# A change to a kernel

A Trainium2 kernel in raw Bass. Each change is traced through the code before it is run; then its result is given, and at the end why.

## The inputs

From the reference program:

~~~python
D_MODEL = 1024
BATCH = 1
SEQ = 256
DEPTH = 2
N_A_LAYERS = DEPTH // 2
N_B_LAYERS = DEPTH - N_A_LAYERS
POOL_WINDOWS = (2, 4, 8, 16)
N_POOL_GROUPS = len(POOL_WINDOWS)
POOL_GROUP = D_MODEL // N_POOL_GROUPS
HEAD_DIM = 128
N_HEADS = D_MODEL // HEAD_DIM
MOBA_BLOCK = 256
MOBA_TOPK = 3
Q_CHUNK = 64
D_FF = ((8 * D_MODEL // 3 + 255) // 256) * 256
ROPE_THETA = 10000.0
EPS = 1e-6
N_SUBLAYERS = 3
N_MOD = 3 * N_SUBLAYERS
MACARON_WEIGHT = 0.5
DEPTH_2 = 1
CHUNK = 64
Q_BLOCK = 128
SSM_WIDTH = 1024
SSM_GROUP = 16
SSM_GROUPS = SSM_WIDTH // SSM_GROUP
SSM_STATE = 64
DT_MIN = 1e-3
DT_MAX = 1e-1
MLA_HEADS = 16
QK_NOPE = 64
QK_ROPE = 32
V_HEAD = 64
Q_LORA = 256
KV_LORA = 256
MLA_WIDTH = MLA_HEADS * V_HEAD
ROPE_BASE = 10000.0
IN_SPLITS = (SSM_WIDTH, SSM_WIDTH, Q_LORA, KV_LORA, QK_ROPE, MLA_WIDTH, D_MODEL, D_MODEL)
IN_WIDTH = sum(IN_SPLITS)
_drawn_inputs = setup_inputs
def setup_inputs(seed=0):
    out = dict(first_inputs(seed))
    for name, value in second_inputs(seed + 1).items():
        if name != "x":
            out[name + "_2"] = value
    return out
def setup_inputs(seed=0):
    import zlib
    import numpy as np
    out = dict(_drawn_inputs(seed))
    spreads = {}
    factors = {'kv_norm': 5.585,
     'k_norm': 8.0,
     'q_norm': 8.0,
     'b_ada_2': 5.838,
     'g_pre_2': 8.0,
     'ssm_log_dt_2': 31.88,
     'ssm_a_re_2': 64.0,
     'ssm_a_im_2': 24.328,
     'ssm_b_re_2': 36.48,
     'ssm_b_im_2': 36.208,
     'ssm_c_re_2': 35.024,
     'ssm_c_im_2': 37.456,
     'b_glu_2': 64.0,
     'g_q_norm_2': 8.0,
     'g_kv_norm_2': 8.0,
     'g_post_2': 64.0}
    for name, (base, spread) in spreads.items():
        noise = np.random.default_rng([zlib.crc32(name.encode()), seed]).standard_normal(out[name].shape)
        drawn = base * np.exp(spread * noise) if base else spread * noise
        out[name] = __import__('jax').numpy.asarray(drawn.astype(out[name].dtype))
    for name, factor in factors.items():
        out[name] = (out[name] * factor).astype(out[name].dtype)
    return out
~~~

## The kernel

This version passes the check below. Parts that the changes do not touch are left out, as marked.

~~~python
from contextlib import ExitStack
import numpy as np
import concourse.bass as bass
from concourse import mybir
F32 = mybir.dt.float32
F32R = mybir.dt.float32r
I32 = mybir.dt.int32
ALU = mybir.AluOpType
ACT = mybir.ActivationFunctionType
AX = mybir.AxisListType.X
P = 128
D = 1024
KT = D // P
T = 256
FFN_TILES = 22
# ... lines 16 to 18 left out
HEADS_2, QK_2, V_2 = 16, 96, 64
TWO_PI = 6.283185307179586
PHASES = [("ffn0", 66), ("pool", 2), ("ffn1", 66), ("kv", 16), ("ffn2", 66), ("q", 8), ("o", 8), ("ffn3", 66),
          ("lat", 4), ("kr", 1), ("u", 8), ("qup", 4), ("kvup", 4), ("zm", 8), ("glm", 8), ("brm", 8),
          ("zs", 8), ("gls", 8), ("glu", 16), ("brs", 8), ("out", 8)]
UNIT, N_UNITS = {}, 0
for _name, _n in PHASES:
    UNIT[_name] = N_UNITS
    N_UNITS += _n
FFN_BASE = [UNIT[f"ffn{f}"] for f in range(4)]
RING, LAND = 4, 4
GW = 512
# ... lines 31 to 38 stand in the diff
TILES = [("ffn0", 22, "d"), ("pool", 8, "d"), ("ffn1", 22, "d"), ("k", 8, "a"), ("ffn2", 22, "d"),
         ("ffn3", 22, "d"), ("lat", 4, "a"), ("kr", 1, "a"),
         ("u", 8, "a"), ("qup", 8, "a"), ("kvup", 12, "a"), ("att2+zm", 16, "x"), ("glm", 8, "a"),
         ("brm", 8, "d"), ("zs", 8, "a"), ("gls", 8, "a"), ("glu", 16, "y"), ("brs", 8, "d"), ("out", 8, "a")]
TILE, OWNER = {}, []
for _name, _n, _who in TILES:
    TILE[_name] = len(OWNER)
    OWNER += {"x": ["d", "a"], "y": ["a", "d"]}.get(_who, [_who] * 2) * (_n // 2) + [_who] * (_n % 2)
TILE_UNITS = {"pool": None, "k": ("kv", 0, 1), "qup": ("qup", 0, 2), "kvup": ("kvup", 0, 3)}
FINISHED, _parts = {}, 0
for _name, _n, _who in TILES:
    if _name.startswith("ffn"):
        continue
    _from = TILE_UNITS.get(_name, (_name, 0, 1))
    for _k in range(_n):
# ... lines 54 to 66 left out
for _name, _n in [("c", 8), ("c2", 8), ("logdt", 32), ("lr", 32), ("li", 32), ("bias", N_MOD), ("norm_g", 48),
                  ("pool_scale", 8), ("kv_norm", 8), ("k_norm", 1), ("q_norm", 1), ("g_pre", 8), ("ssm_d", 8),
                  ("b_glu", 16), ("g_q", 2), ("g_kv", 2), ("g_post", 8)]:
    VEC[_name] = NV
    NV += _n
CON, NC_ = {}, 0
for _name, _n in [("eps", 1), ("ident", 128), ("ones", 128), ("rot1", 128), ("rot2", 96), ("cos1", T), ("sin1", T),
                  ("mask", 2 * T), ("invf", 1), ("eye16", 16)]:
    CON[_name] = NC_
    NC_ += _n
# ... lines 77 to 79 left out
NCH = T // STEP
# ... lines 81 to 85 left out
GATES = [(_name, _n) for _name in ("glm", "brm", "zs", "gls") for _n in range(KT)]
# ... lines 87 to 94 left out
def build_program(nc, stream, gstream, vecs_d, cons_d, mask2_d, band_d, xin, pos_d, ssm_bw, ssm_bn, ssm_c, out):
    with ExitStack() as ctx:
        def sb(name, shape, dt=F32):
            return ctx.enter_context(nc.sbuf_tensor(name, shape, dt))
        def sem(name):
            return ctx.enter_context(nc.semaphore(name))
# ... lines 101 to 116 left out
        coef = sb("coef", [P, 9, 32])
        csil = sb("csil", [P, KT])
        eps_root = sb("eps_root", [P, 1])[:]
        att_s = sb("att_s", [P, 2, 16])
        q_r = sb("q_r", [P, 3, 2 * HEADS_1])
        att1_s = sb("att1_s", [P, 4, 2, 4])
        rope_tab = sb("rope_tab", [P, 4, T])
        arena = sb("arena", [P, 24064])
        def region_at(col, shape):
            v = arena[:, col:col + int(np.prod(shape))]
            names = "abcd"[:len(shape)]
            kw = {names[i]: shape[i] for i in range(1, len(shape))}
            return v.rearrange(f"p ({' '.join(names)}) -> p {' '.join(names)}", **kw) if kw else v
        def region(kb, shape):
            return region_at(kb * 256, shape)
# ... lines 132 to 137 stand in the diff
        v1 = region(48, [2, D])
        t_buf = region(56, [KT, T])
        qT = region(64, [HEADS_1, T])
        t_kv = region(64, [KT, T])
        band = region(44, [4, BAND + P])
        pool_z = region(64, [2, D])
        rope_sq, rope_kn, rope_t = region(56, [2, T]), region(58, [2, T]), region(60, [2, 2, T])
        sm1, pt1 = region(72, [4, 3 * P]), region(32, [2, 3 * P])
        q_sq, q_cos, q_sin = region(56, [4, T]), region(60, [2, T]), region(62, [2, T])
        uT = region(0, [KT, T])
        q2 = region(8, [HEADS_2, T])
        k2 = region(24, [HEADS_2, T])
        v2 = region(40, [2, D])
        ym, zm = region(8, [KT, 2, T])[:, :, 0], region(8, [KT, 2, T])[:, :, 1]
        lat_raw, lat_sq, lat_n = region(64, [4, T]), region(68, [4, T]), region(48, [4, T])
        kr_buf = region(72, [2, T])
        rope2 = rope_tab[0:QK_2, 0:2]
        ang = rope_tab[:, 2:4]
        pos_i, theta, tmp_a, tmp_b = (region(84, [4, T])[:, n] for n in range(4))
        ws2 = [(region(48, [4, T]), region(52, [2, 384])), (region(56, [4, T]), region(60, [2, 384]))]
        sig_t = region(72, [2, T])
        bw, a_rep = region(64, [KT, 2, 64]), region(68, [KT, 2, 64])
        wt, w_m = region(72, [STEP - 1, KT, 2, 64]), [region(84, [KT, 2, 64]), region(88, [KT, 2, 64])]
        c_raw, ca_m = region(52, [2, 32, 16]), [region(56, [2, 32, 16]), region(60, [2, 32, 16])]
        ca = region(74, [2, 32, LAGS, 16])
        bn, ksb = region(64, [2, 32, 32]), region(72, [KT, 64])
        u2, ba2, toep = region(0, [32, NCH]), region(24, [32, 2, 64]), region(64, [32, 64])
        ssm_v, ssm_m = region(56, [2, 512]), region(60, [2, 512])
        ssm_z = [region(8, [2, 8, NCH]), region(12, [2, 8, NCH])]
        rot_t = [[rope_tab[:, a:a + 2].rearrange("p a t -> p (a t)") for a in (0, 2)],
                 [cons[:, CON["cos1"] + a:CON["cos1"] + a + 2 * T] for a in (0, 2 * T)]]
        gel_pairs = region(24, [4, 2, 2 * T])
# ... lines 170 to 173 left out
        zs_t = region(40, [KT, T])
        mrg = region(48, [KT, T])
        gs_t = region(16, [KT, T])
        o_raw = region(8, [KT, T])
# ... lines 178 to 180 left out
        mods = ctx.enter_context(nc.psum_tensor("mods", [P, 512], F32))
        yT = [acc4[:, n // 2, (n % 2) * T:(n % 2 + 1) * T] for n in range(KT)]
        y_out = [nrm, mods]
# ... lines 184 to 197 left out
        g_done = sem("g_done")
        g_red = sem("g_red")
# ... lines 200 to 215 left out
        dve_s, act_s, pool_s = sem("dve_s"), sem("act_s"), sem("pool_s")
        csilu_done, ang_done, sin_done = sem("csilu_done"), sem("ang_done"), sem("sin_done")
        hcos_done = sem("hcos_done")
        hread_done, v_done = sem("hread_done"), sem("v_done")
        hsq_done, hs_done, hrt_done = sem("hsq_done"), sem("hs_done"), sem("hrt_done")
        kn_done, hrot_done, rope_done = sem("kn_done"), sem("hrot_done"), sem("rope_done")
        q_out, q_sqd, q_rotd, q_cosd = sem("q_out"), sem("q_sqd"), sem("q_rotd"), sem("q_cosd")
        q_sind, q_roped, q_sums, q_roots, q_scales = (sem("q_sind"), sem("q_roped"), sem("q_sums"), sem("q_roots"),
                                                      sem("q_scales"))
        sc1_done, masked1, shift1, exp1 = sem("sc1_done"), sem("masked1"), sem("shift1"), sem("exp1")
        prob1, probT1, probc1, av1, av1_lo = sem("prob1"), sem("probT1"), sem("probc1"), sem("av1"), sem("av1_lo")
        s_done, sm_done, mx_done, ex_done = sem("s_done"), sem("sm_done"), sem("mx_done"), sem("ex_done")
        pn_done, pt_done, pe_done = sem("pn_done"), sem("pt_done"), sem("pe_done")
        af_done, ah_done, al_done = sem("af_done"), sem("ah_done"), sem("al_done")
        lsq_done, lsum_done, lrt_done = sem("lsq_done"), sem("lsum_done"), sem("lrt_done")
        krot_done, kr_done, kb_done = sem("krot_done"), sem("kr_done"), sem("kb_done")
        qrot_done, qrope_done = sem("qrot_done"), sem("qrope_done")
        base_done = sem("base_done")
        tab_done = sem("tab_done")
        bu_done, bu_free, zz_done = sem("bu_done"), sem("bu_free"), sem("zz_done")
        y_done, gel_done, gv_done = sem("y_done"), sem("gel_done"), sem("gv_done")
        zm_done = sem("zm_done")
# ... lines 238 to 243 stand in the diff
        def wait_freed(eng, o):
            who, n = freed_count(o)
            eng.wait_ge(freed[who], n)
        def vec(name, a=0, n=1):
            return vecs[:, VEC[name] + a:VEC[name] + a + n]
        def con(name, n):
            return cons[:, CON[name]:CON[name] + n]
        ident, ones = con("ident", P), con("ones", P)
        cos1, sin1 = con("cos1", T), con("sin1", T)
        STAGE = [(M_LAYER[0], 8 + M_LAYER[0], ("norm_g", 0)), (24, 32, ("norm_g", 8)), (48, 56, ("norm_g", 16)),
                 (M_KV, M_KV + 8, ("kv_norm", 0)), (88, 96, ("norm_g", 24)), (112, 120, ("norm_g", 32)),
                 (136, 144, ("norm_g", 40)), (M_2, M_2 + 8, ("g_pre", 0))]
# ... lines 256 to 273 left out
        def products(pe, outs, pairs, start=True, stop=True, **kw):
            last = None
            for n, (lh, ll, rh, rl) in enumerate(pairs):
# ... lines 277 to 285 left out
        def _(sp):
            def g_load(b, i=0):
                if b >= 2:
                    sp.wait_ge(g_done, i * 2 + (b - 1))
                sp.dma_start(g_land[:, b % 2], gstream[i * 2 + b]).then_inc(g_landed[b % 2], 16)
# ... lines 291 to 293 left out
            n_first = CON["ones"] + P
# ... lines 295 to 306 left out
            for f in range(4):
# ... lines 308 to 315 left out
                for reps, vector in SEGMENTS[f]:
# ... lines 317 to 324 left out
                    if f == 3 and vector == "silu":
# ... lines 326 to 408 left out
                sp.wait_ge(gel_stored, 128 * (k + 1))
                sp.dma_start(gel_pairs[:, k, 1].rearrange("p (f t) -> p f t", f=2),
                             g_dram[2 * k:2 * k + 2].rearrange("f c t -> c f t")).then_inc(gel_in, 16)
            for u in range(u, N_UNITS):
                load_unit(sp, u, u % LAND)
            for k in range(KT):
                sp.wait_ge(fin_done, k + 1)
                sp.dma_start(out[:, k], x[:, k]).then_inc(out_st, 16)
            sp.wait_ge(out_st, 16 * KT)
        @block.tensor
        def _(pe):
            def reduce_block(b, i=0):
# ... lines 421 to 427 stand in the diff
                    pe.wait_ge(rt_done, n)
                for k in range(KT):
# ... lines 430 to 435 stand in the diff
                for k in range(KT):
                    if split_sem is not None:
                        pe.wait_ge(split_sem, before + k + 1)
                    pair = (*w_tile(u, k * n_out, n_out), hi[:, k], lo[:, k])
                    m = products(pe, tiles[0:n_out, o % 2, 0:T], [pair], start=(k == 0), stop=(k == KT - 1))
                m.then_inc(used, 1)
            def first_units(u, outs, hi, lo, before, one_bank=False):
                for c in range(2):
                    pe.wait_ge(lo_done, u + c + 1)
                    for k in range(KT):
                        if c == 0:
                            pe.wait_ge(xh_done, before + k + 1)
# ... lines 448 to 495 left out
            def ffn(f, stage, hi=x_hi, lo=x_lo):
# ... lines 497 to 499 left out
                first_units(base, [tiles[:, 0, 0:T], tiles[:, 0, T:2 * T]], hi, lo, KT * stage, one_bank=True)
# ... lines 501 to 503 left out
                if f == 2:
                    pe.wait_ge(v_done, 2)
                out_unit(f, 0, o_unit(base, 0), 0, 0)
                if G_FIRST[f]:
                    reduce_block(b)
                    b += 1
                j0 = 2
                for reps, vector in SEGMENTS[f]:
                    with pe.Fori(0, reps) as i:
                        for m in range(4):
                            j = j0 + m
                            u = g_unit(base, j)
# ... lines 516 to 522 stand in the diff
                    b += 2 * reps if vector else 0
                out_unit(f, FFN_TILES - 1, o_unit(base, FFN_TILES - 1), 0, 0)
            def head_sum(n):
                if n % 4 == 1:
                    pe.wait_ge(hrt_done, n)
                elif n:
                    pe.wait_ge(hread_done, n - 1 if n % 4 else n)
                pe.wait_ge(hsq_done, n + 1)
                nc.tensor.matmul(nrm[:], ones, rope_sq, start=True, stop=True).then_inc(hs_done, 1)
            def head_rot(n):
                pe.wait_ge(hrt_done, min(n + 2, 4 * (n // 4) + 4))
                if n % 4 == 3:
# ... lines 535 to 543 left out
            def attention(n0, groups, tile, qq, kk, vv, parts, vdim, ws, ready, beside=None):
# ... lines 545 to 556 left out
                for g in range(groups):
# ... lines 558 to 562 left out
                    for h in range(2):
                        for qt, kt in ((0, 0), (1, 0), (1, 1)):
                            col = T + 0 if kt else qt * P
                            m = nc.tensor.transpose(acc4[:, 2 + h, col:col + P], sm[:, 2 * h + qt, kt * P:(kt + 1) * P],
# ... lines 567 to 578 left out
                        nc.tensor.matmul(dst, vv[:, 0, head * vdim:(head + 1) * vdim], pt[:, h, 0:T],
                                         start=True, stop=False)
                        m = nc.tensor.matmul(dst[:, P:T], vv[:, 1, head * vdim:(head + 1) * vdim], pt[:, h, T:T + P],
                                             start=False, stop=True)
                    m.then_inc(part_done, 1)
                    if beside:
                        beside(g)
            pe.wait_ge(one_in, 16)
            reduce_block(0)
            reduce_block(1)
            sum_squares(0)
            for b in range(2, G_PRE):
# ... lines 591 to 596 stand in the diff
                for g in range(2):
                    k0 = 4 * q + 2 * g
                    pe.wait_ge(xl_done, KT * 1 + k0 + 2)
                    for tt in range(2):
                        rows = [(x_hi[:, k0 + k, tt * P:(tt + 1) * P], x_lo[:, k0 + k, tt * P:(tt + 1) * P],
                                 w_hi[:, u % RING, (2 * g + k) * 256:(2 * g + k + 1) * 256],
                                 w_lo[:, u % RING, (2 * g + k) * 256:(2 * g + k + 1) * 256]) for k in range(2)]
                        m = products(pe, acc4[:, 2 * tt + q, g * 256:(g + 1) * 256], rows)
                m.then_inc(used, 1)
            pe.wait_ge(band_in, 16)
            for n in range(KT):
                o, g = TILE["pool"] + n, n // 2
                wait_bank(pe, o)
                pe.wait_ge(pz_done, 2 * (n // 4) + 2)
                nc.tensor.matmul(tiles[:, o % 2, 0:BAND], pool_z[:, 0, n * P:(n + 1) * P], band[:, g, 0:BAND],
                                 start=True, stop=False, skip_group_check=True)
                m = nc.tensor.matmul(tiles[:, o % 2, P:T], pool_z[:, 1, n * P:(n + 1) * P], band[:, g, BAND:],
                                     start=False, stop=True, skip_group_check=True)
                m.then_inc(part_done, 1)
                if n == 3:
                    reduce_block(G_POOL)
# ... lines 618 to 623 stand in the diff
                    column_unit(UNIT["kv"] + h, TILE["k"] + h, x_hi, x_lo)
                head_steps(0, h)
            for k in range(KT):
                u = UNIT["kv"] + 8 + k
                pe.wait_ge(lo_done, u + 1)
                for tt in range(2):
                    rows = (x_hi[:, k, tt * P:(tt + 1) * P], x_lo[:, k, tt * P:(tt + 1) * P])
                    for c in range(2):
                        m = products(pe, acc4[:, 2 * tt + c], [(*rows, *w_tile(u, c * 512, 512))], start=(k == 0),
                                     stop=(k == KT - 1))
                m.then_inc(used, 1)
                head_steps(0, 8 + k)
            pe.wait_ge(base_done, 1)
            pe.wait_ge(hread_done, 4)
            for r, s in ((0, 18), (1, 11)):
                m = nc.tensor.transpose(nrm[0:32, r * P:(r + 1) * P], ssm_s[:, s], ident)
# ... lines 640 to 645 stand in the diff
                    pe.wait_ge(q_sind, h - 3)
                pe.wait_ge(lo_done, u + 1)
                m = products(pe, qacc[h], [(*w_tile(u, k * P, P), x_hi[:, k], x_lo[:, k]) for k in range(KT)])
                m.then_inc(used, 1)
            def q_rot(h):
                pe.wait_ge(q_out, h + 1)
                pe.wait_ge(q_sqd, h + 1)
                nc.tensor.matmul(qacc[h], con("rot1", P), qT[:, h], start=True, stop=True).then_inc(q_rotd, 1)
            def q_sum(half):
                pe.wait_ge(q_sqd, 4 * half + 4)
                for h in range(4):
                    for qt in range(2):
                        c = 3 * P + 8 * half + 2 * h + qt
                        m = nc.tensor.matmul(nrm[:, c:c + 1], q_sq[:, h, qt * P:(qt + 1) * P], ones[:, 0:1], start=True,
# ... lines 660 to 675 left out
            def values1(h):
# ... lines 677 to 679 left out
                nc.tensor.matmul(mods[:, 0:T], v1[:, 0, h * P:(h + 1) * P], pt1[:, h % 2, 0:T], start=True, stop=False)
                nc.tensor.matmul(mods[:, P:T], v1[:, 1, h * P:(h + 1) * P], pt1[:, h % 2, T:3 * P], start=False,
# ... lines 682 to 709 left out
            scores1(2)
            q_rot(7)
            pe.wait_ge(probc1, 1)
            q_sum(1)
            values1(0)
            for h in range(1, HEADS_1):
                turn1(h) if h > 1 else (pe.wait_ge(q_roots, 2), turn1(h))
                if h + 2 < HEADS_1:
                    scores1(h + 2)
                o_rows(h - 1)
                values1(h)
            o_rows(HEADS_1 - 1)
# ... lines 722 to 727 stand in the diff
            column_unit(UNIT["kr"], TILE["kr"], x_hi, x_lo, n_out=QK_2)
            for n in range(2):
                column_unit(UNIT["u"] + n, TILE["u"] + n, x_hi, x_lo)
            for q in range(2):
                for k in range(2):
                    pe.wait_ge(lsq_done, 2 * q + k + 1)
                    m = nc.tensor.matmul(nrm[:, q * T:(q + 1) * T], ones, lat_sq[:, 2 * q + k], start=(k == 0),
                                         stop=(k == 1))
            m.then_inc(lsum_done, 1)
            wait_freed(pe, TILE["kr"])
            nc.tensor.matmul(acc4[0:QK_2, 2, 0:T], rot2, kr_buf[0:QK_2, 0], start=True,
                             stop=True).then_inc(krot_done, 1)
# ... lines 740 to 797 left out
            def state_in(f):
# ... lines 799 to 803 left out
                for jj in range(4):
                    for r in range(2):
                        for g in range(2):
                            rows, c = slice(64 * g, 64 * g + 64), r * T + jj * NCH
                            m = nc.tensor.matmul(acc4[rows, f % 4, c:c + NCH], ba2[rows, 4 * f + jj, r],
                                                 u2[rows, 4 * f + jj], start=True, stop=True)
                m.then_inc(bu_done, 1)
            def state_out(f):
# ... lines 812 to 818 left out
                for jj in range(4):
                    j, jz = 4 * f + jj, 4 * (f % 2) + jj
                    for g in range(2):
                        rows = slice(64 * g, 64 * g + 64)
                        dst = y_out[f % 2][rows, jj * NCH:(jj + 1) * NCH]
                        nc.tensor.matmul(dst, toep[rows, j], u2[rows, j], start=True, stop=False)
                        for r in range(2):
                            m = nc.tensor.matmul(dst, ca[rows, r, j, 1:].rearrange("p a b -> p (a b)"), z[rows, r, jz],
                                                 start=False, stop=(r == 1))
                m.then_inc(y_done, 1)
            for i, (nm, n) in enumerate(GATES):
# ... lines 830 to 847 left out
        def _(act):
            chain = [0]
            def link(ins):
                chain[0] += 1
                ins.then_inc(act_s, 1)
                act.wait_ge(act_s, chain[0])
# ... lines 854 to 856 left out
            def squares(n, ready, last_unit=None, beside=None):
# ... lines 858 to 864 left out
                nc.scalar.activation(rx, nrm[:, 0:T], ACT.Sqrt, bias=con("eps", 1), scale=1.0 / D).then_inc(rt_done, 1)
# ... lines 866 to 869 left out
            def norm_hi(stage):
                for k in range(KT):
                    norm_hi_tile(stage, k, t_buf, x_hi)
            def norm_hi_tile(stage, k, t, hi):
                act.wait_ge(t_done, KT * stage + k + 1)
                nc.scalar.activation(hi[:, k], t[:, k], ACT.Identity,
                                     bias=coef[:, stage, 8 + k:9 + k]).then_inc(xh_done, 1)
# ... lines 877 to 883 left out
            def ffn(f, pre):
# ... lines 885 to 890 left out
                for reps, _ in SEGMENTS[f]:
# ... lines 892 to 904 left out
            def head_root(n):
# ... lines 906 to 908 left out
                nc.scalar.activation(rh[:], nrm[:], ACT.Sqrt, bias=con("eps", 1),
# ... lines 910 to 921 left out
            def exps(n, g, ws, scale):
                sm, pt = ws[g % 2]
                act.wait_ge(mx_done, n + 1)
                for r in range(4):
                    nc.scalar.activation(sm[:, r], sm[:, r], ACT.Exp, bias=att_s[:, g % 2, 4 + r:5 + r], scale=scale,
# ... lines 927 to 934 left out
            nc.scalar.activation(csil[:], vec("c", 0, 8), ACT.Silu).then_inc(csilu_done, 1)
            link(nc.scalar.activation(ssm_s[:, 0], vec("logdt", 0, 32), ACT.Exp))
# ... lines 937 to 979 left out
            def q_evacuate(h):
                act.wait_ge(used, UNIT["q"] + h + 1)
                nc.scalar.activation(qT[:, h], qacc[h], ACT.Identity, scale=vec("q_norm")).then_inc(q_out, 1)
# ... lines 983 to 985 left out
            def q_root(half):
                act.wait_ge(q_sums, half + 1)
                c = 3 * P + 8 * half
                nc.scalar.activation(q_r[:, 0, 8 * half:8 * half + 8], nrm[:, c:c + 8], ACT.Sqrt, bias=con("eps", 1),
                                     scale=1.0 / HEAD_DIM).then_inc(q_roots, 1)
            def exp_head(h):
                act.wait_ge(shift1, h + 1)
                for qt, cols in ((0, slice(0, P)), (1, slice(P, 3 * P))):
                    nc.scalar.activation(sm1[:, h % 4, cols], sm1[:, h % 4, cols], ACT.Exp,
                                         bias=att1_s[:, 1, h % 2, qt:qt + 1], scale=q_r[:, 1, 2 * h + qt:2 * h + qt + 1],
# ... lines 996 to 1001 left out
            def out_hi(h):
                act.wait_ge(av1, h + 1)
                nc.scalar.copy(a_hi[:, h], mods[:, 0:T]).then_inc(ah_done, 1)
# ... lines 1005 to 1043 left out
            for n in range(KT):
# ... lines 1045 to 1047 left out
                if n == 1:
                    act.wait_ge(lsum_done, 1)
                    nc.scalar.activation(rh[:], nrm[:], ACT.Sqrt, bias=con("eps", 1),
# ... lines 1051 to 1095 left out
            for i, (nm, n) in enumerate(GATES):
# ... lines 1097 to 1111 left out
            for n in range(KT):
                if n >= 2:
                    act.wait_ge(gv_done, n - 1)
                evacuate(TILE["glu"] + 2 * n, tile_of("glu", 2 * n), sig_t[:, n % 2], ACT.Sigmoid,
                         bias=vec("b_glu", 8 + n))
# ... lines 1117 to 1121 left out
            nc.scalar.copy(x_hi[:, 7], gel_at(7)).then_inc(xh_done, 1)
            for n in range(KT):
                ahead()
                act.wait_ge(af_done, 12 + n + 1)
                nc.scalar.copy(a_hi[:, n], mrg[:, n]).then_inc(ah_done, 1)
            for n in range(KT):
                evacuate(TILE["out"] + n, tile_of("out", n), o_raw[:, n])
                ahead()
                wait_freed(act, TILE["out"] + n)
                nc.scalar.square(t_buf[:, n], o_raw[:, n]).then_inc(sq_done, 1)
            act.wait_ge(nrm_done, 8)
            nc.scalar.activation(rx, nrm[:, 0:T], ACT.Sqrt, bias=con("eps", 1), scale=1.0 / D).then_inc(rt_done, 1)
# ... lines 1134 to 1140 stand in the diff
                ins.then_inc(dve_s, 1)
# ... lines 1142 to 1152 stand in the diff
                    V.scalar_tensor_tensor(out=acc, in0=rows, scalar=cv, in1=acc, op0=ALU.mult,
                                           op1=ALU.add).then_inc(g_done if k == 7 else g_step, 1)
            def g_block(b):
                for k in range(8):
                    g_part(b, k, "silu")
            def hidden(f, j, i, per):
                base, nd = FFN_BASE[f], OWNER[:TILE[f"ffn{f}"]].count("d")
                J = FFN_TILES * f + j
                dve.wait_ge(silu_done, i * per + (J + 1))
                V.tensor_tensor(hid[:, j % 2], silu_b[:, j % 2], tiles[:, j % 2, T:2 * T],
                                ALU.mult).then_inc(freed["d"], 1)
                dve.wait_ge(freed["d"], i * per + (nd + j + 1))
                if j >= 2 or per:
                    dve.wait_ge(used, i * 12 + (base + 3 * (j - 2) + 4 + 1))
                V.tensor_copy(h_hi[:, j % 2], hid[:, j % 2]).then_inc(hh_done, 1)
                dve.wait_ge(hh_done, i * per + (J + 1))
# ... lines 1169 to 1175 stand in the diff
                else:
                    link(V.scalar_tensor_tensor(out=coef[:, stage, 16:24], in0=coef[:, stage, 24:32], scalar=1.0,
# ... lines 1178 to 1184 stand in the diff
                link(V.tensor_tensor(coef[:, stage, 8:16], mods[:, sh:sh + 8], vec("bias", sh, 8), ALU.add))
            def root(n):
                dve.wait_ge(rt_done, n + 1)
                link(V.reciprocal(rx, rx))
            def norm_t(stage):
                for k in range(KT):
                    norm_tile(stage, k, t_buf)
                for k in range(KT):
                    norm_lo(stage, k, t_buf, x_hi, x_lo)
            def norm_tile(stage, k, t):
                V.scalar_tensor_tensor(out=t[:, k], in0=x[:, k], scalar=coef[:, stage, k:k + 1], in1=rx,
                                       op0=ALU.mult, op1=ALU.mult).then_inc(t_done, 1)
            def norm_lo(stage, k, t, hi, lo):
                n = stage
                dve.wait_ge(xh_done, KT * n + k + 1)
                dve.wait_ge(t_done, KT * n + k + 1)
                V.scalar_tensor_tensor(out=lo[:, k], in0=t[:, k], scalar=coef[:, stage, 8 + k:9 + k],
                                       in1=hi[:, k].bitcast(F32), op0=ALU.add, op1=ALU.subtract).then_inc(xl_done, 1)
            def update(k, src, stage, signal):
                V.scalar_tensor_tensor(out=x[:, k], in0=src, scalar=coef[:, stage, 16 + k:17 + k], in1=x[:, k],
                                       op0=ALU.mult, op1=ALU.add).then_inc(signal, 1)
            def power_part(n):
# ... lines 1207 to 1217 left out
                else:
                    V.tensor_tensor(new[:, :, 1], w_m[0][:, :, 1], w_m[1][:, :, 0], ALU.add).then_inc(w_made, 1)
                    dve.wait_ge(w_made, k + 1)
            def out_power(k):
# ... lines 1222 to 1233 left out
                else:
                    V.tensor_tensor(ca[:, 0, :, k], ca_m[0][:, 0], ca_m[1][:, 1], ALU.add)
                    V.tensor_tensor(ca[:, 1, :, k], ca_m[0][:, 1], ca_m[1][:, 0], ALU.subtract).then_inc(ca_done, 1)
                dve.wait_ge(ca_done, k + 1)
            def ffn(f, stage, pre, gate_col, ahead_units, next_stage):
# ... lines 1239 to 1246 left out
                for reps, vector in SEGMENTS[f]:
                    with dve.Fori(0, reps) as i:
                        for m in range(4):
                            j, u = j0 + m, g_unit(base, j0 + m)
                            for s in range(3):
                                split_lo(dve, u + s, i)
                                if vector:
                                    g_part(b + m // 2, 4 * (m % 2) + s, vector, i)
                                else:
                                    power_part(3 * m + s)
                            hidden(f, j - 1, i, 4)
                            if vector:
# ... lines 1259 to 1265 stand in the diff
                    split_lo(dve, u)
                gate_coef(stage, gate_col, 0.5)
                for k in range(KT):
                    if k < KT - 2:
                        dve.wait_ge(y_bank, 3 * f + (3 if f == 3 else 0) + k // 2 + 1)
                    else:
                        dve.wait_ge(used, base + 66)
                    update(k, yT[k], stage, x_upd)
                norm_coef(next_stage)
                split_lo(dve, ahead_units[2])
            dve.wait_ge(csilu_done, 1)
            dve.wait_ge(vec_in, 16)
            for b in range(G_PRE):
                g_block(b)
                if b == 1:
                    dve.wait_ge(den_done, 1)
                    V.reciprocal(ssm_s[:, 12], ssm_s[:, 12]).then_inc(den_done, 1)
            root(0)
            norm_coef(0)
            split_lo(dve, 0)
            norm_t(0)
            split_lo(dve, 1)
            split_lo(dve, 2)
            def rng(name, a, b):
                return range(UNIT[name] + a, UNIT[name] + b)
            def split(units):
                for u in units:
                    split_lo(dve, u)
            ffn(0, 0, 3, 16, [*rng("pool", 0, 2), UNIT["ffn1"]], 1)
            gate_coef(1, 40, vec("pool_scale", 0, 8))
            dve.wait_ge(base_done, 1)
            for k in range(4):
                g_part(G_POOL, k, "silu")
            root(1)
# ... lines 1300 to 1306 stand in the diff
            split_lo(dve, UNIT["ffn1"] + 1)
            norm_coef(2)
            root(2)
            norm_t(2)
            split_lo(dve, UNIT["ffn1"] + 2)
            ffn(1, 2, 3, 64, rng("kv", 0, 3), 3)
            def head_norm(n, raw, weight):
                if n:
                    dve.wait_ge(hcos_done, n)
                dve.wait_ge(hrt_done, n + 1)
                link(V.reciprocal(rh[:], rh[:]))
                V.scalar_tensor_tensor(out=rope_kn, in0=raw, scalar=weight,
                                       in1=rh[:].rearrange("p (h t) -> p h t", h=2), op0=ALU.mult,
                                       op1=ALU.mult).then_inc(kn_done, 1)
            def head_rope(n, raw):
# ... lines 1322 to 1327 left out
                V.tensor_tensor(raw, rope_t[:, 0], rope_t[:, 1], ALU.add).then_inc(rope_done, 1)
# ... lines 1329 to 1339 left out
            for h in range(16):
                head_steps(0, h, kT, vec("k_norm"))
# ... lines 1342 to 1350 left out
            def scores_max(n, g, ws):
# ... lines 1352 to 1356 left out
                V.tensor_tensor(sm.rearrange("p (h q) t -> p h (q t)", h=2), acc4[:, 0:2],
                                con("mask", 2 * T).unsqueeze(1).to_broadcast([P, 2, 2 * T]),
                                ALU.add).then_inc(sm_done, 1)
# ... lines 1360 to 1369 left out
            def q_rope(h):
# ... lines 1371 to 1374 left out
                V.tensor_tensor(qT[:, h], q_cos[:, h % 2], q_sin[:, h % 2], ALU.add).then_inc(q_roped, 1)
# ... lines 1376 to 1381 left out
            def max_head(h):
# ... lines 1383 to 1385 left out
                V.tensor_tensor(sm1[:, h % 4], tiles[:, h % 2, 0:3 * P], con("mask", 3 * P), ALU.add).then_inc(masked1, 1)
# ... lines 1387 to 1397 left out
            def out_lo(h):
                dve.wait_ge(ah_done, h + 1)
                V.tensor_tensor(a_lo[:, h], mods[:, 0:T], a_hi[:, h].bitcast(F32), ALU.subtract).then_inc(av1_lo, 1)
# ... lines 1401 to 1403 left out
            gate_coef(5, 128, 1.0)
# ... lines 1405 to 1454 left out
            dve.wait_ge(g_red, N_G)
            link(V.tensor_tensor(coef[:, 8, 24:32], mods[:, 176:184], vec("bias", 176, 8), ALU.add))
            link(V.tensor_tensor(coef[:, 8, 0:8], coef[:, 8, 24:32], vec("g_post", 0, 8), ALU.mult))
            R = slice(64, 96)
            for n in range(KT):
                ahead()
                if n == 2:
                    dve.wait_ge(lrt_done, 1)
                    link(V.reciprocal(rh[:], rh[:]))
                    for k in range(4):
                        V.scalar_tensor_tensor(out=lat_n[:, k], in0=lat_raw[:, k],
                                               scalar=vec("g_q", k) if k < 2 else vec("g_kv", k - 2),
                                               in1=rh[:, (k // 2) * T:(k // 2 + 1) * T], op0=ALU.mult,
                                               op1=ALU.mult).then_inc(af_done, 1)
                if n == 4:
# ... lines 1470 to 1473 left out
                    V.tensor_tensor(kr_buf[R, 1], kr_buf[R, 1], rope_t[R, 0, 0], ALU.add).then_inc(kr_done, 1)
# ... lines 1475 to 1484 left out
            def q2_rope(g):
                pair = q2[0:QK_2, 2 * g:2 * g + 2]
                c2, s2 = (rope2[:, n].unsqueeze(1).to_broadcast([QK_2, 2, T]) for n in range(2))
# ... lines 1488 to 1490 left out
                V.tensor_tensor(rope_t[0:QK_2, 0], pair, c2, ALU.mult)
                rotated = acc4[0:QK_2, 2 + g % 2].rearrange("p (h t) -> p h t", h=2)
                link(V.tensor_tensor(rope_t[0:QK_2, 1], rotated, s2, ALU.mult))
                V.tensor_tensor(pair, rope_t[0:QK_2, 0], rope_t[0:QK_2, 1], ALU.add).then_inc(qrope_done, 1)
# ... lines 1495 to 1505 left out
            for g in range(8):
# ... lines 1507 to 1513 left out
                if g == 5:
                    dve.wait_ge(k_copied, 1)
                    for f in range(KT):
                        m = V.scalar_tensor_tensor(out=ksb[:, f, 0:16], in0=con("eye16", 16), scalar=vec("ssm_d", f),
                                                   in1=ksb[:, f, 0:16], op0=ALU.mult, op1=ALU.add)
# ... lines 1519 to 1524 left out
            def ssm_part(n):
                k, part = divmod(n, 4)
                (cs, sn), v, (m0, m1), z = rot_t[k % 2], ssm_v, (ssm_m[:, 0], ssm_m[:, 1]), ssm_z[k % 2]
                if part == 0:
# ... lines 1529 to 1540 left out
                    V.tensor_tensor(v[:, 0], v[:, 0], m0, ALU.add).then_inc(bu_free, 1)
                    link(V.tensor_tensor(v[:, 1], v[:, 1], m1, ALU.subtract))
                elif part in (1, 2):
                    for j in range(8):
                        mag = ssm_s[:, 19, 8 * k + j:8 * k + j + 1].to_broadcast([P, NCH])
                        row = v[:, part - 1, j * NCH:(j + 1) * NCH]
                        m = V.tensor_tensor_scan(row, mag, row, 0.0, ALU.mult, ALU.add)
# ... lines 1548 to 1551 left out
                else:
# ... lines 1553 to 1555 left out
                    rows = lambda t: t.rearrange("p (j c) -> p j c", c=NCH)[:, :, 0:NCH - 1]
                    V.tensor_tensor(z[:, 0, :, 1:], z[:, 0, :, 1:], rows(m0), ALU.subtract)
                    V.tensor_tensor(z[:, 1, :, 1:], z[:, 1, :, 1:], rows(m1), ALU.add).then_inc(zz_done, 1)
# ... lines 1559 to 1567 left out
            for i, (nm, n) in enumerate(GATES):
# ... lines 1569 to 1580 left out
            for n in range(KT):
                wait_tile(dve, TILE["glu"] + 2 * n + 1)
                wait_freed(dve, TILE["glu"] + 2 * n)
                V.scalar_tensor_tensor(out=gel_at(n), in0=tiles[:, (TILE["glu"] + 2 * n + 1) % 2, 0:T],
                                       scalar=vec("b_glu", n), in1=sig_t[:, n % 2], op0=ALU.add,
# ... lines 1586 to 1595 left out
            for n in range(KT):
# ... lines 1597 to 1600 left out
                V.tensor_tensor(mrg[:, n], mrg[:, n], gel_at(n), ALU.add).then_inc(af_done, 1)
# ... lines 1602 to 1607 left out
            for k in range(KT):
                V.scalar_tensor_tensor(out=t_buf[:, k], in0=o_raw[:, k], scalar=coef[:, 8, k:k + 1], in1=rx,
                                       op0=ALU.mult, op1=ALU.mult).then_inc(t_done, 1)
                if k:
                    dve.wait_ge(t_done, KT * N_STAGES + k)
                    V.tensor_tensor(x[:, k - 1], x[:, k - 1], t_buf[:, k - 1], ALU.add).then_inc(fin_done, 1)
            dve.wait_ge(t_done, KT * N_STAGES + KT)
            V.tensor_tensor(x[:, 7], x[:, 7], t_buf[:, 7], ALU.add).then_inc(fin_done, 1)
        @block.gpsimd
        def _(pool):
            chain = [0]
            G = nc.gpsimd
            def link(ins):
                chain[0] += 1
                ins.then_inc(pool_s, 1)
                pool.wait_ge(pool_s, chain[0])
            def cmul(out_, a, b, tmp, last=None):
# ... lines 1625 to 1630 left out
                m = G.tensor_tensor(out_[1], out_[1], tmp, ALU.add)
# ... lines 1632 to 1635 left out
            def reduce_angle(th, out_s, out_c, tmp, tmp2, tmp3):
                for out_, quarter in ((out_s, 0.0), (out_c, 0.25)):
                    link(G.tensor_scalar(tmp, th, 1.0 / TWO_PI, quarter, ALU.mult, ALU.add))
                    link(G.tensor_scalar(tmp, tmp, 12582912.0, None, ALU.add))
                    link(G.tensor_scalar(tmp, tmp, -12582912.0, None, ALU.add))
                    a = th
                    for part in (-6.28125, -0.0019350051879882812, -(TWO_PI - 6.28125 - 0.0019350051879882812)):
                        link(G.tensor_scalar(tmp3, tmp, part, None, ALU.mult))
                        link(G.tensor_tensor(tmp2, a, tmp3, ALU.add))
                        a = tmp2
                    link(G.tensor_scalar(tmp2, tmp2, quarter * TWO_PI, 3.1415925, ALU.add, ALU.min))
                    link(G.tensor_scalar(out_, tmp2, -3.1415925, None, ALU.max))
            S = lambda n: ssm_s[:, n]
            lr, li = vec("lr", 0, 32), vec("li", 0, 32)
# ... lines 1650 to 1658 left out
            link(G.tensor_scalar(S(10), S(18), -1.0, None, ALU.add))
# ... lines 1660 to 1664 left out
            G.tensor_tensor(S(12), S(12), S(13), ALU.add).then_inc(den_done, 1)
# ... lines 1666 to 1668 left out
            link(G.tensor_tensor(S(13), S(13), S(14), ALU.add))
# ... lines 1670 to 1675 left out
            tmp = region(40, [32, 8])
# ... lines 1677 to 1693 left out
            G.memset(tmp[:, :, 0:1], 0.0).then_inc(base_done, 1)
            pool.wait_ge(base_done, 1)
# ... lines 1696 to 1739 left out
            for k in range(4):
                (cs, sn), z = rot_t[k % 2], ssm_z[k % 2]
                rows = lambda t: t.rearrange("p (j c) -> p j c", c=NCH)[:, :, 0:NCH - 1]
# ... lines 1743 to 1745 left out
                link(G.tensor_tensor(z[:, 0, :, 1:], rows(ssm_v[:, 0]), rows(cs), ALU.mult))
                G.tensor_tensor(z[:, 1, :, 1:], rows(ssm_v[:, 0]), rows(sn), ALU.mult).then_inc(zp_done, 1)
# ... lines 1748 to 1757 left out
def ffn_units(w_in, w_out):
    gate_up, rows = columns(w_in), w_out.reshape(FFN_TILES, P, D)
    out = np.empty((66, P, WIDTH), w_in.dtype)
    for j in range(FFN_TILES):
        out[g_unit(0, j)] = gate_up[j]
        out[g_unit(0, j) + 1] = gate_up[FFN_TILES + j]
        out[o_unit(0, j)] = rows[j]
# ... lines 1765 to 1767 left out
def constants():
# ... lines 1769 to 1771 left out
    put("ones", np.ones((P, P), np.float32))
# ... lines 1773 to 1788 left out
    rows, t = np.arange(P)[:, None], np.arange(T)[None, :]
    band = np.zeros((P, 4, BAND + P), np.float32)
    for g, w in enumerate(POOL_W):
        mean = (1.0 / np.minimum(t + 1, w)).astype(np.float32)
        for part, (first, cols) in enumerate(((0, slice(0, BAND)), (P, slice(P, T)))):
            back = (t - rows - first)[:, cols]
# ... lines 1795 to 1801 left out
def kernel(**inp):
# ... lines 1803 to 1829 left out
    blocks = lambda w: w.reshape(8, P, -1, GW).transpose(2, 1, 0, 3)
    gstream = np.concatenate([blocks(a["ada_w"][0]), blocks(a["kv_ada_w"]), blocks(a["ada_w"][1]),
                              blocks(a["w_ada_2"][0])])
    bias = np.concatenate([a["ada_b"][0], a["kv_ada_b"], a["ada_b"][1], a["b_ada_2"][0]])
    states = lambda v: v.reshape(32, P).T
    vecs = np.concatenate([
        tiled(a["c"]), tiled(a["c_2"]), states(np.repeat(a["ssm_log_dt_2"][0], 64)), states(a["ssm_a_re_2"][0]),
        states(a["ssm_a_im_2"][0]), tiled(bias), tiled(a["norm_g"]), tiled(a["pool_scale"]), tiled(a["kv_norm"]),
# ... lines 1838 to 1842 left out
    for c, part in enumerate(("re", "im")):
# ... lines 1844 to 1866 left out
~~~

## The check

Each version is built for the chip and then run in the instruction-level simulator with its race detector on. The run must end, and the outputs must be finite and agree with the reference within bounds. A version can fail by a data race, a semaphore race, a deadlock, NaN or inf, wrong values, a read of memory that it has not written, or a refusal by the build. The simulator fills memory that was never written with NaN and refuses most reads of bytes that still belong to an earlier tile. The race detector takes semaphore waits and drains, with what follows from them, as order. Queue order serves between TensorE's matmuls and transposes, except in the row-tile case below; on another engine it does not order a compute instruction's write after an earlier compute instruction's read, whatever the distance. It also counts as data races, when nothing orders them, two engines on one PSUM bank and 32-partition quadrant, reads included; two matmuls from different row tiles of one tiling mode into one bank and quadrant; and two Pool instructions in which different Q7 cores both read or both write the same 16 partitions, the cores being counted from each operand's start partition. A wait on an engine's compute instruction covers its earlier compute instructions. Most reads of SBUF or PSUM bytes last written under another tensor's name are refused, padding included.

## Change 1, to the kernel above

~~~diff
--- before.py
+++ after.py
@@ -31,8 +31,10 @@
 N_G = 46
 G_PRE, G_POOL = 4, 15
 G_FIRST = [1, 1, 1, 0]
-SEGMENTS = [[(5, "silu")], [(5, "silu")], [(5, "silu")], [(1, "silu"), (3, "c2"), (1, None)]]
+SEGMENTS = [[(3, "silu"), (1, "silu"), (1, "silu")]] * 3 + [[(1, "silu"), (2, "c2"), (1, "c2"), (1, None)]]
 G_FFN = [4, 16, 27, 38]
+LATER = [[11, 12, 13, 14], [23, 24, 25, 26], [34, 35, 36, 37], [44, 45]]
+LATE_ACC = {_b: (_f, _n) for _f, _blocks in enumerate(LATER) for _n, _b in enumerate(_blocks)}
 M_LAYER = [0, 88]
 M_KV, M_2 = 72, 160
 N_MOD = 184
@@ -132,6 +134,7 @@
         rx = region(36, [T])
         g_land = region(0, [2, 8, GW])
         g_acc = region(32, [2, GW])
+        late_acc = [region(76, [4, GW]), region(40, [4, GW])]
         silu_b = region(36, [2, T])
         hid = region(38, [2, T])
         kT = region(40, [HEADS_1, T])
@@ -238,6 +241,17 @@
         vs_done, zp_done = sem("vs_done"), sem("zp_done")
         fin_done = sem("fin_done")
         done_sem = {"used": used, "part": part_done}
+        def acc_of(b):
+            if b in LATE_ACC:
+                f, n = LATE_ACC[b]
+                return late_acc[f // 3][:, n]
+            return g_acc[:, b % 2]
+        def acc_before(b):
+            if b in LATE_ACC:
+                f, n = LATE_ACC[b]
+                return LATER[f - 1][n] if f in (1, 2) else -1
+            same = [o for o in range(b % 2, b, 2) if o not in LATE_ACC]
+            return same[-1] if same else -1
         def wait_tile(eng, o):
             which, n = FINISHED[o]
             eng.wait_ge(done_sem[which], n)
@@ -421,7 +435,7 @@
                 pe.wait_ge(g_done, i * 2 + (b + 1))
                 for q in range(4):
                     m = nc.tensor.matmul(mods[:, bass.ds(i * 8 + (4 * b + q), 1)],
-                                         g_acc[:, b % 2, q * P:(q + 1) * P], ones[:, 0:1], start=True, stop=True)
+                                         acc_of(b)[:, q * P:(q + 1) * P], ones[:, 0:1], start=True, stop=True)
                 m.then_inc(g_red, 1)
             def sum_squares(n):
                 if n:
@@ -430,6 +444,9 @@
                     pe.wait_ge(sq_done, KT * n + k + 1)
                     m = nc.tensor.matmul(nrm[:, 0:T], ones, t_buf[:, k], start=(k == 0), stop=(k == KT - 1))
                 m.then_inc(nrm_done, 1)
+            def reduce_later(f):
+                for b in LATER[f]:
+                    reduce_block(b)
             def column_unit(u, o, hi, lo, split_sem=None, before=0, n_out=P):
                 wait_bank(pe, o)
                 pe.wait_ge(lo_done, u + 1)
@@ -516,7 +533,7 @@
                             pe.wait_ge(freed["d"], i * 4 + (nd + j - 1))
                             gate_unit(base, j, u, i, hi, lo)
                             up_unit(j, u + 1, i, hi, lo)
-                            if vector and m % 2 == 1:
+                            if vector and m % 2 == 1 and b + m // 2 not in LATE_ACC:
                                 reduce_block(b + m // 2, i)
                             out_unit(f, j - 1, u + 2, i, 4)
                     j0 += 4 * reps
@@ -591,6 +608,7 @@
                 reduce_block(b)
             ffn(0, 0)
             sum_squares(1)
+            reduce_later(0)
             for q in range(2):
                 u = UNIT["pool"] + q
                 pe.wait_ge(lo_done, u + 1)
@@ -618,6 +636,7 @@
             sum_squares(2)
             ffn(1, 2)
             sum_squares(3)
+            reduce_later(1)
             first_columns(UNIT["kv"], TILE["k"], KT * 3)
             for h in range(HEADS_1):
                 if h >= 2:
@@ -640,6 +659,7 @@
             m.then_inc(a_turned, 1)
             ffn(2, 4, a_hi, a_lo)
             sum_squares(4)
+            reduce_later(2)
             def q_unit(h):
                 u = UNIT["q"] + h
                 if h >= 4:
@@ -722,6 +742,7 @@
             sum_squares(5)
             ffn(3, 6)
             sum_squares(6)
+            reduce_later(3)
             first_columns(UNIT["lat"], TILE["lat"], KT * 7)
             for n in range(2, 4):
                 column_unit(UNIT["lat"] + n, TILE["lat"] + n, x_hi, x_lo)
@@ -1134,7 +1155,6 @@
         @block.vector
         def _(dve):
             chain = [0]
-            blocks = [G_PRE]
             V = nc.vector
             def link(ins):
                 chain[0] += 1
@@ -1142,11 +1162,11 @@
                 dve.wait_ge(dve_s, chain[0])
             def g_part(b, k, vector, i=0):
                 cv = csil[:, k:k + 1] if vector == "silu" else vec("c2", k)
-                acc, rows = g_acc[:, b % 2], g_land[:, b % 2, k]
+                acc, rows = acc_of(b), g_land[:, b % 2, k]
                 if k == 0:
                     dve.wait_ge(g_landed[b % 2], i * 16 + 16 * (b // 2 + 1))
-                    if b >= 2:
-                        dve.wait_ge(g_red, i * 2 + (b - 1))
+                    if acc_before(b) >= 0:
+                        dve.wait_ge(g_red, i * 2 + (acc_before(b) + 1))
                     V.tensor_scalar(acc, rows, cv, None, ALU.mult).then_inc(g_step, 1)
                 else:
                     dve.wait_ge(g_step, i * 14 + (7 * b + k))
@@ -1169,7 +1189,7 @@
                 V.tensor_tensor(h_lo[:, j % 2], hid[:, j % 2], h_hi[:, j % 2].bitcast(F32),
                                 ALU.subtract).then_inc(h_done, 1)
             def gate_coef(stage, col, weight):
-                dve.wait_ge(g_red, blocks[0])
+                dve.wait_ge(g_red, (col + 8) // 4)
                 link(V.tensor_tensor(coef[:, stage, 24:32], mods[:, col:col + 8], vec("bias", col, 8), ALU.add))
                 if isinstance(weight, float):
                     link(V.tensor_scalar(coef[:, stage, 16:24], coef[:, stage, 24:32], 1.0, weight, ALU.add, ALU.mult))
@@ -1178,7 +1198,7 @@
                                                 in1=weight, op0=ALU.add, op1=ALU.mult))
             def norm_coef(stage):
                 sh, sc, (gname, g0) = STAGE[stage]
-                dve.wait_ge(g_red, blocks[0])
+                dve.wait_ge(g_red, (max(sh, sc) + 8) // 4)
                 link(V.tensor_tensor(coef[:, stage, 24:32], mods[:, sc:sc + 8], vec("bias", sc, 8), ALU.add))
                 link(V.scalar_tensor_tensor(out=coef[:, stage, 0:8], in0=coef[:, stage, 24:32], scalar=1.0,
                                             in1=vec(gname, g0, 8), op0=ALU.add, op1=ALU.mult))
@@ -1259,7 +1279,6 @@
                                 g_part(b + m // 2, 4 * (m % 2) + 3, vector, i)
                     j0 += 4 * reps
                     b += 2 * reps if vector else 0
-                blocks[0] = b
                 split_lo(dve, o_unit(base, 21))
                 hidden(f, 21, 0, 0)
                 for u in ahead_units[:2]:
@@ -1300,7 +1319,6 @@
             norm_t(1)
             for k in range(4, 8):
                 g_part(G_POOL, k, "silu")
-            blocks[0] += 1
             for k in range(KT):
                 wait_tile(dve, TILE["pool"] + k)
                 update(k, tiles[:, k % 2, 0:T], 1, freed["d"])
~~~

### Trace

1. Hunks in diff order.
- Constants: `SEGMENTS` is cut finer. `LATER` and `LATE_ACC` name blocks 11-14, 23-26, 34-37 and 44-45.
- Regions: `late_acc` is added at KB 76-84 and KB 40-48 of `arena`.
- Helpers: `acc_of` and `acc_before` choose an accumulator and its previous user.
- PE `reduce_block`: the stationary operand comes from `acc_of(b)`, and the output is still `mods`.
- PE `reduce_later(f)` is defined. The loop skips late blocks, and the four calls come after `sum_squares(1)`, `(3)`, `(4)` and `(6)`.
- DVE: `blocks` is gone. `g_part` waits by `acc_before`.
- DVE: `gate_coef` and `norm_coef` wait on `g_red` only up to their own columns.
- DVE: the two updates of `blocks[0]` are removed.

2. Do the segments still cover the same trips? ffn0 has 3+1+1 = 5 reps. From b=5 the first segment does blocks 5-10, then 11-12, then 13-14. ffn1 does 17-22, 23-24, 25-26. ffn2 does 28-33, 34-35, 36-37. ffn3 does 38-39, 40-43, 44-45, then the None rep. `LATER` matches these, each late block lies in a one-rep segment, and the total is 46 = `N_G`. The SP and ACT loop bodies are left out. The printed DVE and PE loops advance with `j0 += 4 * reps` and `b += 2 * reps`, so the counts close.

3. Do the new accumulators fit and stay clear of others? KB 76-84 is 4*512 = 2048 columns from 19456 to 21504, within 24064. The overlapping names are `wt` (72-84, if STEP is 4), `sm1` (72-78) and `ca` (from 74). `sm1` is written after ffn2. `max_head` reads score tiles, whose matmuls follow `reduce_later(2)` in PE order, so a wait on those matmuls covers the reduction; the wait line itself is left out. `wt` belongs to the None segment of ffn3, after blocks 34-37 were reduced. KB 40-48 was `kT`, whose last readers are attention 1 before ffn3. No fault shows in the printed lines.

4. Does each accumulator's rewrite follow its last read? Block 23 gives `acc_before` = 11 and waits `g_red` >= 12; block 26 waits 15. Both are met by `reduce_later(0)`. Block 15 goes back to 9 and waits 10. Block 16 goes back to 10 and waits 11. Block 17 waits 16 and block 18 waits 17, each plus 2i, which is right for blocks 19 to 22.

5. ffn2 is irregular. Block 28 has 22 as its last even non-late predecessor, so the wait is 23 + 2i. On trip i=1 the instruction handles block 30, which overwrites block 28's sums, yet waits only for 25 where 29 would be exact. Is that a race? Before rep 1, DVE ran `hidden(f, 4, 0, 4)` in rep 0 at m=3, with the wait `used >= base + 3*(4-2) + 4 + 1` = base + 11. That counts unit base+10, which is `o_unit` of j=2. PE issues that unit at m=1 (j=3), after `reduce_block(28)` at the same m. The wait covers PE's earlier instructions, so block 28 has been read. Trip 2 shifts by `i * 12` in the same way. Closed by the `used` wait in `hidden`. Block 29 waits 28 + 2i, which is exact.

6. ffn3: block 38 waits 33 and 39 waits 34, each in a one-rep segment. Block 40 waits 39 + 2i and 41 waits 40 + 2i, both right. Blocks 44 and 45 go to fresh slots.

7. Order of `g_red`: PE reduces 4, 5-10, then 11-14, then 15, so the count after block b is still b+1. `g_done` for 11-14 comes from DVE inside the ffn0 loop, before anything PE needs from DVE's tail. No cycle appears: `gate_coef(0, 16)` needs 6 and `norm_coef(1)` needs (32+8)/4 = 10, both reached in the loop. `gate_coef(1, 40)` needs 12, reached in `reduce_later(0)`.

8. Are the columns complete at these counts? Block b fills columns 4b to 4b+3. Columns 40-47 need blocks 10 and 11, count 12. Columns 24-39 need count 10. Columns 48-63 need 16. `M_KV` columns 72-87 need 22. The values are right.

9. Who else is on the `mods` bank while DVE reads it? `mods` is `[P, 512]` F32, exactly one 2 KiB bank, and each reduction matmul writes all four quadrants of a column. The removed wait on `blocks[0]` made every issued reduction complete before DVE read. After the change the read needs some other order.

10. `gate_coef(0, 16)`: PE's `reduce_later(0)` is behind `sum_squares(1)`, which waits `sq_done` up to 16. Those squares are of the x that `update` writes after `gate_coef`. That read appears ordered by this chain.

11. `norm_coef(1)` follows the eight updates. It waits `g_red` >= 10, long satisfied, and reads `mods[:, 32:40]` and `mods[:, 24:32]`. Meanwhile the last `x_upd` releases the ACT square, `sum_squares(1)`, and then `reduce_later(0)`, which writes columns 44-59. `reduce_block` waits only `g_done`, already met, and `sum_squares` waits only `rt_done` and `sq_done`. None of these printed PE waits names a DVE instruction after `norm_coef(1)`. The ACT `squares` body is left out, so this one is strongly suspected.

12. `gate_coef(1, 40, vec("pool_scale", 0, 8))` needs no unseen line. DVE waits `g_red` >= (40+8)//4 = 12, met by block 11's last matmul. PE goes straight on in `for b in LATER[f]` to blocks 12, 13 and 14, waiting only `g_done` >= 13, 14, 15, met in the ffn0 loop. Their twelve matmuls write columns 48-59 while DVE reads columns 40-47 of the same bank and quadrants. The read follows block 11 but is ordered neither before nor after blocks 12-14. The later `base_done` wait comes after the read. The columns are disjoint, but the Trainium skill's PSUM page says a TensorE write and a VectorE read of one bank and quadrant collide even at disjoint columns, and asks for semaphore guarding by bank.

13. Similar places: after ffn1, `norm_coef(3)` waits 22 while blocks 23-26 may be reduced; after ffn2, `norm_coef(4)` waits 26 beside 34-37. After ffn3, `norm_coef` of stage 7 (columns 160-175) waits 44 beside 44-45. These have the shape of step 11.

14. Weighing: segment counts, slot reuse, `g_red` order and coefficient columns all hold, and no deadlock or wrong sum was found. The unordered pair in step 12 is present on every schedule, since no semaphore links DVE's read to the matmuls of blocks 12-14. The pair in step 11 would come slightly earlier in the same phase and is of the same kind. The forecast is that the race detector reports PE and DVE on the `mods` bank around the end of ffn0.

Verdict before the run: it fails with a data race (chance of passing: 4 in 100).

### Result

The version failed with a data race.

~~~text
PsumBankConflict: PSUM bank conflict (core 0): PE WRITE(mods) and the earlier DVE READ(mods) both use PSUM bank 7, partitions 0-31, and nothing orders them: the earlier instruction is DVE instruction #288 and engine PE is only synchronized with DVE instructions through #285.
Prior Instruction I-13616 : DVE TensorTensor wait:S[dve_s]>=8 out=[dt.float32@coef_set+40:[[288, 128], [1, 8]]] in=[dt.float32@mods_set+24:[[512, 128], [1, 8]], dt.float32@vecs_set+136:[[406, 128], [1, 8]]] op=AluOpType.add  update:S[dve_s]++1
Current Instruction I-2603 :  PE Matmult wait:S[g_done]>=12 out=[dt.float32@mods_set+44:[[512, 128], [1, 1]]] in=[dt.float32@cons_set+129:[[1522, 128], [1, 1]], dt.float32@arena_set+19456:[[24064, 128], [1, 128]]] start_tensor_calc=True stop_tensor_calc=True tile_size=(128, 128) tile_position=(0, 0) 
~~~

## Trying a fix

Step 11 found this pair. DVE instruction #288 writes `coef_set+40`, stage 1's `coef[:, stage, 8:16]`, from `mods_set+24`, which is `norm_coef(1)`. PE's matmul waits `g_done` >= 12 and writes `mods_set+44`, block 11's first column, while PE is synchronized only through #285.

~~~diff
--- before.py
+++ after.py
@@ -220,4 +220,5 @@
         csilu_done, ang_done, sin_done = sem("csilu_done"), sem("ang_done"), sem("sin_done")
         hcos_done = sem("hcos_done")
+        mods_read = sem("mods_read")
         hread_done, v_done = sem("hread_done"), sem("v_done")
         hsq_done, hs_done, hrt_done = sem("hsq_done"), sem("hs_done"), sem("hrt_done")
@@ -446,4 +447,5 @@
                 m.then_inc(nrm_done, 1)
             def reduce_later(f):
+                pe.wait_ge(mods_read, f + 1)
                 for b in LATER[f]:
                     reduce_block(b)
@@ -1156,4 +1158,5 @@
         def _(dve):
             chain = [0]
+            blocks = [G_PRE]
             V = nc.vector
             def link(ins):
@@ -1190,5 +1193,5 @@
                                 ALU.subtract).then_inc(h_done, 1)
             def gate_coef(stage, col, weight):
-                dve.wait_ge(g_red, (col + 8) // 4)
+                dve.wait_ge(g_red, blocks[0])
                 link(V.tensor_tensor(coef[:, stage, 24:32], mods[:, col:col + 8], vec("bias", col, 8), ALU.add))
                 if isinstance(weight, float):
@@ -1197,11 +1200,16 @@
                     link(V.scalar_tensor_tensor(out=coef[:, stage, 16:24], in0=coef[:, stage, 24:32], scalar=1.0,
                                                 in1=weight, op0=ALU.add, op1=ALU.mult))
-            def norm_coef(stage):
+            def norm_coef(stage, reads=None):
                 sh, sc, (gname, g0) = STAGE[stage]
-                dve.wait_ge(g_red, (max(sh, sc) + 8) // 4)
+                dve.wait_ge(g_red, blocks[0])
                 link(V.tensor_tensor(coef[:, stage, 24:32], mods[:, sc:sc + 8], vec("bias", sc, 8), ALU.add))
                 link(V.scalar_tensor_tensor(out=coef[:, stage, 0:8], in0=coef[:, stage, 24:32], scalar=1.0,
                                             in1=vec(gname, g0, 8), op0=ALU.add, op1=ALU.mult))
-                link(V.tensor_tensor(coef[:, stage, 8:16], mods[:, sh:sh + 8], vec("bias", sh, 8), ALU.add))
+                shift = V.tensor_tensor(coef[:, stage, 8:16], mods[:, sh:sh + 8], vec("bias", sh, 8), ALU.add)
+                if reads is None:
+                    link(shift)
+                else:
+                    shift.then_inc(mods_read, 1)
+                    dve.wait_ge(mods_read, reads)
             def root(n):
                 dve.wait_ge(rt_done, n + 1)
@@ -1280,4 +1288,5 @@
                     j0 += 4 * reps
                     b += 2 * reps if vector else 0
+                blocks[0] = LATER[f][0]
                 split_lo(dve, o_unit(base, 21))
                 hidden(f, 21, 0, 0)
@@ -1291,5 +1300,6 @@
                         dve.wait_ge(used, base + 66)
                     update(k, yT[k], stage, x_upd)
-                norm_coef(next_stage)
+                norm_coef(next_stage, f + 1)
+                blocks[0] = LATER[f][-1] + 1
                 split_lo(dve, ahead_units[2])
             dve.wait_ge(csilu_done, 1)
@@ -1324,4 +1334,5 @@
                 update(k, tiles[:, k % 2, 0:T], 1, freed["d"])
             split_lo(dve, UNIT["ffn1"] + 1)
+            blocks[0] += 1
             norm_coef(2)
             root(2)
~~~

`mods_read` puts each late batch after `norm_coef(next_stage)`. The restored `blocks` counts, 4, 11, 15, 16, 23, 27, 34, 38, 44 and 46, put each `gate_coef` and `norm_coef` read after every reduction issued, so step 12's pair closes too. No cycle appears, since `norm_coef(next_stage)` needs only reductions made in the loop. The risks are one more semaphore, and an overlap of `late_acc` with a region used in left-out lines, which the first fault may have hidden. The order looks sound, so passing is likely. Chance of passing: 80 in 100.

The patched version passed the check.

The run confirms that ordering both sides of the `mods` reads passes; the patched version was not run on a chip. It cures the fault. It gives up the column-only waits and the overlap of a late batch with `norm_coef(next_stage)`. "needs only reductions made in the loop" is false: count 11 also includes blocks 0-3 and 4, reduced before it. No run tested the `blocks` hunks alone.

## Why change 1 failed

The deciding rule is in the message and in the Trainium skill's PSUM page: a TensorE write and a VectorE read in one bank and quadrant collide even at disjoint columns. Before the change, blocks 11-14 were reduced inside the loop, and `dve.wait_ge(g_red, blocks[0])` put the reads after them. A chip could raise `PSUM_COLLISION` and return wrong data when they overlap in time (not run).

The trace in hindsight. The forecast was right. Step 11 found the reported pair. It rested on the left-out `squares` body, and the message settles it. Step 14 ranked step 12 as certain and rightly placed step 11 earlier.

Step 13 is false in "after ffn2, `norm_coef(4)` waits 26 beside 34-37". PE's `ffn(2, 4, a_hi, a_lo)` takes stage 4 as its input, so that read comes before ffn2, and the block its wait of 104//4 = 26 leaves open is 26. Beside blocks 34-37 the likely reads are `norm_coef(5)`, with 128//4 = 32, and `gate_coef(5, 128, 1.0)`, with 136//4 = 34; their calls' place after ffn2 rests on left-out lines.

Step 12's pair was not reached in the failing version, whose run stopped at step 11's. In the patched version `gate_coef(1, 40, ...)` waits for count 15, so that pair is ordered. Step 3 left `max_head`'s wait unseen; the pass fits its reading for the simulator.

To carry over. When PSUM reductions are moved later and a reader's wait is narrowed to its own columns, check every read by another engine in the same bank and quadrant against the moved matmuls: one of the two must finish before the other starts, whatever columns they use.
